# A change to a kernel

A Trainium2 kernel in raw Bass. Each change is traced through the code before it is run; then its result is given, and at the end why.

## The inputs

From the reference program:

~~~python
D_MODEL = 1024
BATCH = 1
SEQ = 2048
DEPTH = 1
MIX_WIDTH = D_MODEL
RWKV_WIDTH = MIX_WIDTH // 2
POOL_WIDTH = MIX_WIDTH - RWKV_WIDTH
HEAD_DIM = 64
RWKV_HEADS = RWKV_WIDTH // HEAD_DIM
DECAY_LORA = 64
AAA_LORA = 64
GATE_LORA = 128
POOL_WINDOWS = (2, 4, 8, 16)
POOL_GROUPS = len(POOL_WINDOWS)
POOL_GROUP_DIM = POOL_WIDTH // POOL_GROUPS
RWKV_COLS = 3 * RWKV_WIDTH + DECAY_LORA + AAA_LORA + GATE_LORA
IN_COLS = RWKV_COLS + POOL_WIDTH
RWKV_SPLITS = (RWKV_WIDTH, 2 * RWKV_WIDTH, 3 * RWKV_WIDTH,
               3 * RWKV_WIDTH + DECAY_LORA, 3 * RWKV_WIDTH + DECAY_LORA + AAA_LORA)
D_FF = 2816
CONV_WIDTH = 3
NORM_EPS = 1e-6
GN_EPS = 64e-5
kernel_name = 'hymba_rwkv7_pool_convffn'
_drawn_inputs = setup_inputs
def setup_inputs(seed: int = 0) -> dict:
    key = jax.random.key(seed)
    ks = jax.random.split(key, 24)
    n = lambda k, s: jax.random.normal(k, s, jnp.float32)
    L = DEPTH
    return {
        'x': n(ks[0], (BATCH, SEQ, D_MODEL)),
        'pre_mix_norm': 1.0 + 0.05 * n(ks[1], (L, D_MODEL)),
        'w_in': n(ks[2], (L, D_MODEL, IN_COLS)) * D_MODEL ** -0.5,
        'mu_shift': jax.random.uniform(ks[3], (L, RWKV_COLS), jnp.float32),
        'w0': -1.0 + 0.5 * n(ks[4], (L, RWKV_WIDTH)),
        'w_decay_up': n(ks[5], (L, DECAY_LORA, RWKV_WIDTH)) * 0.5 * DECAY_LORA ** -0.5,
        'a0': 0.1 * n(ks[6], (L, RWKV_WIDTH)),
        'w_aaa_up': n(ks[7], (L, AAA_LORA, RWKV_WIDTH)) * 0.5 * AAA_LORA ** -0.5,
        'w_gate_up': n(ks[8], (L, GATE_LORA, RWKV_WIDTH)) * GATE_LORA ** -0.5,
        'k_k': 0.85 + 0.05 * n(ks[9], (L, RWKV_WIDTH)),
        'k_a': 1.0 + 0.05 * n(ks[10], (L, RWKV_WIDTH)),
        'r_k': 0.1 * n(ks[11], (L, RWKV_HEADS, HEAD_DIM)),
        'ln_x_w': 1.0 + 0.05 * n(ks[12], (L, RWKV_WIDTH)),
        'ln_x_b': 0.01 * n(ks[13], (L, RWKV_WIDTH)),
        'w_pool': n(ks[14], (L, POOL_GROUPS, POOL_GROUP_DIM, POOL_GROUP_DIM)) * POOL_GROUP_DIM ** -0.5,
        'pool_scale': 1.0 + 0.05 * n(ks[15], (L, POOL_WIDTH)),
        'w_out': n(ks[16], (L, MIX_WIDTH, D_MODEL)) * MIX_WIDTH ** -0.5,
        'post_mix_norm': 1.0 + 0.05 * n(ks[17], (L, D_MODEL)),
        'pre_ffn_norm': 1.0 + 0.05 * n(ks[18], (L, D_MODEL)),
        'w_up': n(ks[19], (L, D_MODEL, 2 * D_FF)) * D_MODEL ** -0.5,
        'conv_w': n(ks[20], (L, CONV_WIDTH, 2 * D_FF)) * CONV_WIDTH ** -0.5,
        'conv_b': 0.01 * n(ks[21], (L, 2 * D_FF)),
        'w_down': n(ks[22], (L, D_FF, D_MODEL)) * D_FF ** -0.5,
        'post_ffn_norm': 1.0 + 0.05 * n(ks[23], (L, D_MODEL)),
    }
def setup_inputs(seed=0):
    import zlib
    import numpy as np
    out = dict(_drawn_inputs(seed))
    spreads = {}
    factors = {'k_k': 8.0, 'ln_x_b': 8.0, 'conv_b': 6.668}
    for name, (base, spread) in spreads.items():
        noise = np.random.default_rng([zlib.crc32(name.encode()), seed]).standard_normal(out[name].shape)
        drawn = base * np.exp(spread * noise) if base else spread * noise
        out[name] = jnp.asarray(drawn.astype(out[name].dtype))
    for name, factor in factors.items():
        out[name] = (out[name] * factor).astype(out[name].dtype)
    return out
~~~

## The kernel

This version passes the check below. Parts that the changes do not touch are left out, as marked.

~~~python
import math
from contextlib import ExitStack
import numpy as np
import concourse.bass as bass
from concourse import mybir
F32 = mybir.dt.float32
F32R = mybir.dt.float32r
ALU = mybir.AluOpType
ACT = mybir.ActivationFunctionType
AX = mybir.AxisListType
P = 128
D_MODEL, SEQ = 1024, 2048
# ... lines 13 to 19 left out
TB = 512
BLOCKS = SEQ // TB
TT = TB // P
KT = D_MODEL // P
# ... lines 24 to 28 left out
C = 32
SC = P
CH = SC // C
UNITS = PAIRS * CH
DBL = UNITS // 2
# ... lines 34 to 36 left out
CONSTS = {}
def _layout():
    at = 0
# ... lines 40 to 70 left out
def const_view(a, name):
    at, size, shape = CONSTS[name]
    v = a["consts"][:, at:at + size]
    return v.rearrange("p (a b) -> p a b", b=shape[1]) if len(shape) == 2 else v
class Steps:
    def __init__(self, eng, sem, base=0):
        self.eng, self.sem, self.base, self.n = eng, sem, base, 0
# ... lines 78 to 81 left out
    def wait(self, n=None):
# ... lines 83 to 86 left out
ONE = 1
# ... lines 88 to 97 left out
def phase_project(nc, a, scr):
    ctx, sems = ExitStack(), []
    with ctx:
        def sb(name, shape, dt=F32):
            return ctx.enter_context(nc.sbuf_tensor("p1_" + name, shape, dt))
        def sem(name):
            sems.append(ctx.enter_context(nc.semaphore("p1_" + name)))
            return sems[-1]
        xin = sb("xin", [P, TT, D_MODEL])
        hT_hi = sb("hT_hi", [P, KT, TB], F32R)
        hT_lo = sb("hT_lo", [P, KT, TB], F32R)
        w_raw = [sb(f"w_raw{i}", [P, KT, P]) for i in range(2)]
        w_hi = [sb(f"w_hi{i}", [P, KT, P], F32R) for i in range(2)]
        w_lo = [sb(f"w_lo{i}", [P, KT, P], F32R) for i in range(2)]
# ... lines 112 to 120 left out
        ident = sb("ident", [P, P])
# ... lines 122 to 134 left out
        ss = sb("ss", [P, TT])
        rstd = sb("rstd", [P, TT])
# ... lines 137 to 139 left out
        ptr = ctx.enter_context(nc.psum_tensor("p1_ptr", [P, 2, TB], F32))
        ppr = [ctx.enter_context(nc.psum_tensor(f"p1_ppr{i}", [P, TB], F32)) for i in range(2)]
        pm = ctx.enter_context(nc.psum_tensor("p1_pm", [P, 4, TB], F32))
        s_par = sem("params_loaded")
        s_const = sem("constants_built")
        s_x = [sem(f"x_loaded{t}") for t in range(TT)]
        s_xs = sem("x_scaled")
        s_ss = sem("sum_squares")
        s_sq = sem("rms_root")
        s_rs = sem("rms_recip")
        s_tr = sem("transposed")
        s_hh = sem("hT_hi_ready")
        s_ht = sem("hT_ready")
        s_w = [sem(f"w_loaded{i}") for i in range(2)]
        s_wh = sem("w_hi_ready")
        s_wl = sem("w_lo_ready")
# ... lines 156 to 176 left out
        s_at = sem("a_ready")
# ... lines 178 to 184 left out
        xv = a["x"][0].rearrange("(t p) d -> p t d", p=P)
# ... lines 186 to 196 left out
        def stages(i):
            if not isinstance(i, int):
# ... lines 199 to 202 left out
        credit(nc, sems)
        with nc.Block() as block:
            @block.sync
            def _(sp):
                def load_x(i):
                    for t in range(TT):
                        sp.dma_start(xin[:, t, :], xv[:, i * TT + t, :]).then_inc(s_x[t], 16)
                def load_w(n, f):
                    if not isinstance(n, int) or n >= 2:
                        sp.wait_ge(s_wh, ONE + n - 1)
                        sp.wait_ge(s_wl, ONE + n - 1)
                    sp.dma_start(w_raw[f % 2][:, :, :], wv[:, :, column(f):column(f) + P]).then_inc(s_w[f % 2], 16)
# ... lines 215 to 217 left out
                with nc.allow_non_contiguous_dma(reason="per-feature parameters, once"):
                    sp.dma_start(gain[:, :], a["pre_mix_norm"][0].rearrange("(t p) -> p t", p=P)).then_inc(s_par, 16)
                    for slot, start, tiles in ((LORA, 12 * P, 2), (R0, 0, 12)):
                        sp.dma_start(mu[:, slot:slot + tiles], a["mu_shift"][0, start:start + tiles * P].rearrange("(t p) -> p t", p=P)
                                     ).then_inc(s_par, 16)
                    for i, name in ((W0, "w0"), (A0, "a0"), (KKW, "k_k"), (KA, "k_a"), (PSC, "pool_scale")):
                        sp.dma_start(par[:, i, :], a[name][0].rearrange("(t p) -> p t", p=P)).then_inc(s_par, 16)
                    sp.dma_start(par[:, RK, :], a["r_k"][0].rearrange("h d -> (h d)").rearrange("(t p) -> p t", p=P)
                                 ).then_inc(s_par, 16)
                    for dst, key in ((ident[:, :], "ident"), (head_ones[:, :], "head_ones"), (reset[:, :], "reset"),
                                     (cinv[:, :, :], "cinv"), (head_sums[:, :, :], "head_sums")):
                        sp.dma_start(dst, const_view(a, key)).then_inc(s_par, 16)
                    sp.dma_start(head_spread[:, :, :], const_view(a, "head_spread")[0:2 * PAIRS]).then_inc(s_par, 16)
                    sp.dma_start(wlora[0:DECAY_LORA, :], a["w_decay_up"][0]).then_inc(s_par, 16)
                    sp.dma_start(wlora[DECAY_LORA:P, :], a["w_aaa_up"][0]).then_inc(s_par, 16)
                    sp.dma_start(wgate[:, :], a["w_gate_up"][0]).then_inc(s_par, 16)
                    sp.dma_start(wpool[:, :, :], a["w_pool"][0].rearrange("g c d -> c g d")).then_inc(s_par, 16)
# ... lines 235 to 251 left out
            def _(gp):
                nc.gpsimd.memset(eps[:, :], NORM_EPS)
                nc.gpsimd.memset(proj[:, :, TB:TB + HALO], 0.0).then_inc(s_const, 1)
                gp.wait_ge(s_const, ONE + 1)
                def low_w(n, f):
                    gp.wait_ge(s_wh, ONE + n + 1)
                    nc.gpsimd.tensor_tensor(w_lo[f % 2][:, :, :], w_raw[f % 2][:, :, :], w_hi[f % 2][:, :, :].bitcast(F32),
                                            ALU.subtract).then_inc(s_wl, 1)
                def diff(b, f):
                    if f == 0:
                        gp.wait_ge(s_store, ONE + b * (16 * STORES))
                    gp.wait_ge(s_prf, ONE + b * FT + f + 1)
                    nc.gpsimd.tensor_tensor(um[:, f, :], proj[:, f, HALO - 1:HALO - 1 + TB],
                                            proj[:, f, HALO:HALO + TB], ALU.subtract).then_inc(s_diff, 1)
# ... lines 266 to 282 left out
            def _(act):
                act.wait_ge(s_const, ONE + 1)
                def norm_squares(i):
                    if not isinstance(i, int) or i > 0:
                        act.wait_ge(s_ht, ONE + i * KT)
                    for t in range(TT):
                        act.wait_ge(s_x[t], ONE + i * 16 + 16)
                        if t or not isinstance(i, int) or i > 0:
                            act.wait_ge(s_ss, ONE + i * TT + t)
                        nc.scalar.activation(ptr[:, :, :].rearrange("p a t -> p (a t)"), xin[:, t, :], ACT.Square,
                                             accum_out=ss[:, t:t + 1]).then_inc(s_ss, 1)
                def norm_root(i):
                    act.wait_ge(s_ss, ONE + i * TT + TT)
                    nc.scalar.activation(rstd[:, :], ss[:, :], ACT.Sqrt, scale=1.0 / D_MODEL, bias=eps[:, 0:1]).then_inc(s_sq, 1)
                def norm_scale(i):
                    act.wait_ge(s_rs, ONE + i + 1)
                    for t in range(TT):
                        nc.scalar.activation(xin[:, t, :], xin[:, t, :], ACT.Copy, scale=rstd[:, t:t + 1]).then_inc(s_xs, 1)
                def high_w(n, f, blocks):
                    act.wait_ge(s_w[f % 2], ONE + blocks * (FT // 2 * 16) + (f // 2 + 1) * 16)
                    nc.scalar.activation(w_hi[f % 2][:, :, :], w_raw[f % 2][:, :, :], ACT.Copy).then_inc(s_wh, 1)
                def read_proj(i, f):
# ... lines 305 to 311 left out
                    nc.scalar.activation(proj[:, f, 0:HALO], proj[:, f, TB:TB + HALO], ACT.Copy).then_inc(s_halo, 1)
                    act.wait_ge(s_halo, ONE + n + 1)
                    nc.scalar.activation(proj[:, f, HALO:HALO + TB], ppr[f % 2][:, :], ACT.Copy).then_inc(s_prf, 1)
                def store(dst, src, b, done):
                    act.dma_start(scr[dst][:, :, bass.ds(b * TB, TB)], src).then_inc(done, 16)
# ... lines 317 to 332 left out
                def gates(b):
                    act.wait_ge(s_mm, ONE + b * MM + 3)
                    act.wait_ge(s_pstore, ONE + b * 16)
                    nc.scalar.activation(gate[:, :, :], pm[:, :, :], ACT.Copy).then_inc(s_mmr, 1)
# ... lines 337 to 340 left out
                def pool_out(b):
# ... lines 342 to 347 left out
                    act.dma_start(scr["mix"][:, PAIRS:2 * PAIRS, bass.ds(b * TB, TB)], gate[:, :, :]).then_inc(s_pstore, 16)
# ... lines 349 to 422 left out
            def _(dve):
# ... lines 424 to 436 left out
                def pool(b, st):
                    dve.wait_ge(s_store, ONE + b * (16 * STORES))
                    dve.wait_ge(s_at, ONE + b)
                    for g in range(PAIRS):
# ... lines 441 to 443 left out
                        src, dst, other = u, sA, sB
                        for l in range(g + 1):
# ... lines 446 to 449 left out
                            src, dst, other = dst, other, dst
# ... lines 451 to 518 left out
            def _(pe):
# ... lines 520 to 556 left out
                def body(i):
                    project, finish, more = stages(i)
                    if project:
                        pe.wait_ge(s_xs, ONE + i * TT + TT)
# ... lines 561 to 566 left out
                    for pair in range(FT // 2):
                        for f in (2 * pair, 2 * pair + 1):
# ... lines 569 to 571 left out
                            pe.wait_ge(s_wh, ONE + n + 1)
                            pe.wait_ge(s_wl, ONE + n + 1)
# ... lines 574 to 584 left out
def phase_recur(nc, a, scr):
    ctx, sems = ExitStack(), []
    with ctx:
        def sb(name, shape, dt=F32):
            return ctx.enter_context(nc.sbuf_tensor("p2_" + name, shape, dt))
        def sem(name):
            sems.append(ctx.enter_context(nc.semaphore("p2_" + name)))
            return sems[-1]
        H = HEAD_DIM
        LEVELS = 5
        N = SEQ // SC
        def two(name, shape):
            return [sb(f"{name}{i}", shape) for i in range(2)]
# ... lines 598 to 603 left out
        bk = two("bk", [P, PAIRS, CH, P])
        ab = two("ab", [P, PAIRS, CH // 2, P])
        vb = two("vb", [P, PAIRS, CH // 2, P])
        wr = two("wr", [P, PAIRS, CH, P])
        aab = two("aab", [P, DBL, P])
        aak = two("aak", [P, DBL, P])
        ark = two("ark", [P, UNITS, 2 * C])
        bkt = two("bkt", [P, UNITS, P])
        uv = two("uv", [P, PAIRS, CH, H])
# ... lines 613 to 618 stand in the diff
        vd = sb("vd", [P, DBL, H])
        z0 = sb("z0", [P, DBL, H])
# ... lines 621 to 624 left out
        y2 = sb("y2", [P, DBL, H])
        yb = sb("yb", [P, DBL, 2, H])
        stat = sb("stat", [P, 4, DBL])
# ... lines 628 to 630 left out
        ident = sb("ident", [P, P])
        ident2 = sb("ident2", [P, H])
        ident4 = sb("ident4", [P, C])
        strict = sb("strict", [P, C])
        causal = sb("causal", [P, C])
        levels = sb("levels", [P, LEVELS, C])
        rows = sb("rows", [P, 2 * C])
        hrow = sb("hrow", [P, 2])
        lnw = sb("lnw", [P, PAIRS])
        lnb = sb("lnb", [P, PAIRS])
        bank = ctx.enter_context(nc.psum_tensor("p2_bank", [P, 8, 512], F32))
        YB, SB, XB, GB, ROT = 0, 2, 3, 4, (6, 7)
        ybank = bank[:, YB:YB + 2, :].rearrange("p b (u v) -> p (b u) v", v=H)
        tcol = bank[:, XB, 0:DBL * C].rearrange("p (d s) -> p d s", s=C)
# ... lines 645 to 650 stand in the diff
        s_rb = sem("r_built")
        s_av = sem("a_v_built")
        s_gram = sem("gram_done")
        s_aab = sem("aab_masked")
# ... lines 655 to 660 stand in the diff
        s_xt = sem("x_transposed")
        s_full = [sem(f"turn_bank{b}_full") for b in ROT]
# ... lines 663 to 716 left out
        def job(i, name):
            _, a2, _, c = stages(i)
            t, before = TURN[name][0], 0
            for other in JOBS[:JOBS.index(name)]:
                if TURN[other][0] == t and (c if other == "y" else a2):
                    before += 1
            return t, turns(i)[t] + before
        credit(nc, sems)
# ... lines 725 to 737 stand in the diff
                        n = i + 2
                        tok = bass.ds(n * SC, SC)
# ... lines 740 to 742 left out
                            sp.wait_ge(s_rb, ONE + (i + 1) * 4)
                            sp.wait_ge(s_gram, ONE + i + 1)
# ... lines 745 to 750 stand in the diff
                        sp.wait_ge(s_mo, ONE + n)
                        for dst, key in ((bonus[:, :, :], "bonus"), (gate[:, :, :], "g")):
                            sp.dma_start(dst, scr[key][:, :, tok]).then_inc(s_in2, 16)
                        sp.wait_ge(s_mo, ONE + i)
                        sp.dma_start(scr["mix"][:, 0:PAIRS, tok], mo[:, :, :]).then_inc(s_mix, 16)
                iterations(nc.sync, body)
# ... lines 757 to 766 stand in the diff
                gp.wait_ge(s_const, ONE + 1)
                def body(i, p):
                    a1, a2, b, c = stages(i)
                    if c:
                        gp.wait_ge(s_yc, ONE + i)
                        yv = y[:].rearrange("p j c v -> p (j c) v")
                        nc.gpsimd.tensor_tensor(y2[:, :, :], yv, yv, ALU.mult).then_inc(s_sq, 1)
                    if a1:
                        n = i + 2
                        gp.wait_ge(s_in, ONE + n * 80 + 80)
                        if b:
                            t, k = job(i - 1, "bk3")
                            gp.wait_ge(s_full[t], ONE + k + 1)
                        if c:
                            gp.wait_ge(s_sq, ONE + i)
                        gp.sem_inc(s_go, 1)
# ... lines 783 to 790 left out
                    if c:
                        if a1:
                            gp.wait_ge(s_bk, ONE + i * 8 + 24)
                        gp.wait_ge(s_in2, ONE + i * 32)
                        t, k = job(i, "y")
                        gp.wait_ge(s_read[t], ONE + k + 1)
                        nc.gpsimd.tensor_tensor(mo[:, :, :], mo[:, :, :], bonus[:, :, :], ALU.add).then_inc(s_add, 1)
                        gp.wait_ge(s_add, ONE + i)
                        nc.gpsimd.tensor_tensor(mo[:, :, :], mo[:, :, :], gate[:, :, :], ALU.mult).then_inc(s_mo, 1)
                iterations(nc.gpsimd, body)
# ... lines 801 to 806 stand in the diff
                    q = 1 - p
                    def read(name, *copies):
                        t, k = job(i, name)
                        act.wait_ge(s_full[t], ONE + k + 1)
                        for out_ap, in_ap in copies:
                            last = nc.scalar.activation(out_ap, in_ap(bank[:, ROT[t], :]), ACT.Copy)
                        last.then_inc(s_read[t], 1)
                    def read_t1(l):
                        act.wait_ge(s_t1, ONE + (i + 1) * 4 + l)
                        nc.scalar.activation(t1[:, :, :], tcol, ACT.Copy).then_inc(s_t1r, 1)
                    def half(n):
# ... lines 818 to 838 left out
                    if a1:
                        n = i + 2
                        act.wait_ge(s_in, ONE + n * 80 + 80)
                        for e in range(2):
                            for h in range(2):
                                off = 64 * e + 32 * h
                                nc.scalar.activation(
                                    ab[p][64 * h:64 * h + 64, :, :, off:off + C],
                                    by_parity(ar[p][64 * h:64 * h + 64, 0, :, :].rearrange("p j (c t) -> p j c t", t=C), e),
                                    ACT.Copy).then_inc(s_av, 1)
                        for e in range(2):
                            for h in range(2):
                                off = 64 * (1 - e) + 32 * h
                                nc.scalar.activation(
                                    vb[p][64 * h:64 * h + 64, :, :, off:off + C],
                                    by_parity(vt[64 * h:64 * h + 64, :, :].rearrange("p j (c t) -> p j c t", t=C), e),
                                    ACT.Copy).then_inc(s_av, 1)
# ... lines 856 to 863 left out
                    if c:
                        t, k = job(i, "y")
                        act.wait_ge(s_full[t], ONE + k + 1)
                        act.wait_ge(s_mix, ONE + (i - 1) * 16)
                        for j in range(PAIRS):
                            last = nc.scalar.activation(mo[:, j, :], bank[:, ROT[t], j * SC:(j + 1) * SC], ACT.Identity,
                                                        scale=lnw[:, j:j + 1], bias=lnb[:, j:j + 1])
                        last.then_inc(s_read[t], 1)
                    if a2:
                        read("z0", (z0[:, :, :], half(H)))
                        for n in range(2):
                            read(f"w{n}", *((by_parity(wr[q][:, 2 * n:2 * n + 2, :, 64 * e:64 * e + 64], e),
                                             lambda v, e=e: v.rearrange("p (j c n) -> p j c n", j=2, n=P)[:, :, :, 64 * e:64 * e + 64])
                                            for e in range(2)))
                        read("z", (z[q][:, :, :, :], lambda v: v.rearrange("p (j c v) -> p j c v", j=PAIRS, v=H)))
# ... lines 879 to 884 stand in the diff
                def body(i, p):
                    a1, a2, b, c = stages(i)
                    q = 1 - p
# ... lines 888 to 895 stand in the diff
                        dve.wait_ge(s_xc, ONE + n)
                        for k in range(4):
                            r = slice(32 * k, 32 * k + 32)
                            last = nc.vector.transpose(xt[r, :, 32 * k:32 * k + 32], x[r, :, :])
                        last.then_inc(s_xt, 1)
# ... lines 901 to 906 left out
                    def advance(c4):
# ... lines 908 to 912 left out
                        nc.vector.tensor_tensor(state[:, :, :], sumst[:, :, :],
                                                pq[:, :, c4:c4 + 1].to_broadcast([P, PAIRS, H]), ALU.mult).then_inc(s_sn, 1)
                        dve.wait_ge(s_sn, ONE + n)
                    if b:
                        nc.vector.tensor_copy(pq[:, :, :], scr["pend"][:, :, bass.ds(i * CH, CH)]).then_inc(s_pq, 1)
# ... lines 918 to 924 left out
                    if c:
# ... lines 926 to 929 left out
                        nc.vector.tensor_scalar(stat[:, 0, :], stat[:, 0, :], -1.0 / H, None, ALU.mult).then_inc(s_gn, 1)
# ... lines 931 to 936 left out
                    if c:
                        dve.wait_ge(s_gn, ONE + g + 2)
                        nc.vector.tensor_tensor(yv, yv, stat[:, 0, :].unsqueeze(2).to_broadcast([P, DBL, H]), ALU.add).then_inc(s_yc, 1)
# ... lines 940 to 959 left out
                    if c:
                        dve.wait_ge(s_gn, ONE + g + 3)
                        nc.vector.tensor_tensor(yv, yv, stat[:, 3, :].unsqueeze(2).to_broadcast([P, DBL, H]), ALU.mult).then_inc(s_yc2, 1)
# ... lines 963 to 975 left out
                    if a1:
# ... lines 977 to 983 left out
                        last.then_inc(s_aab, 1)
                        for k in range(4):
                            e, r, col = 1 - k // 2, slice(32 * k, 32 * k + 32), 32 * ((k + 2) % 4)
                            m = strict[r, :].unsqueeze(1).unsqueeze(1).to_broadcast([32, PAIRS, CH // 2, C])
                            nc.vector.tensor_tensor(aak[p][r, :, col:col + 32].rearrange("p (j c) t -> p j c t", c=CH // 2),
                                                    by_parity(g[r, :, :, 0:C], e), m, ALU.mult)
# ... lines 990 to 992 left out
                        for k in range(4):
                            r = slice(32 * k, 32 * k + 32)
                            m = causal[r, :].unsqueeze(1).to_broadcast([32, UNITS, C])
                            last = nc.vector.tensor_tensor(ark[p][r, :, 32 * (k % 2):32 * (k % 2) + 32], g2[r, :, C:2 * C], m, ALU.mult)
                        last.then_inc(s_gr, 1)
                iterations(nc.vector, body)
# ... lines 999 to 1004 stand in the diff
                    q = 1 - p
                    def turn(name, matmul, count):
                        t, k = job(i, name)
                        pe.wait_ge(s_read[t], ONE + k)
# ... lines 1009 to 1019 stand in the diff
                            last = nc.tensor.matmul(tcol[:, d, :], aab[q][:, d, :], x[:, d, :], start=True, stop=True)
                        last.then_inc(s_t1, 1)
                    def x_product(l):
                        pe.wait_ge(s_t1r, ONE + (i + 1) * 4 + l)
                        pe.wait_ge(s_xt, ONE + (i + 1) * LEVELS + l)
                        for d in range(DBL):
                            last = nc.tensor.matmul(xcol[:, d, :], xt[:, d, :], t1[:, d, :], start=True, stop=True)
                        last.then_inc(s_x2, 1)
# ... lines 1028 to 1047 left out
                    def grams(n):
# ... lines 1049 to 1051 left out
                        for j in range(2 * n, 2 * n + 2):
                            for u in range(CH):
                                k = (j - 2 * n) * CH + u
                                last = nc.tensor.matmul(bank[:, GB + n, k * 64:(k + 1) * 64], bk[p][:, j, u, :],
# ... lines 1056 to 1058 left out
                    if b:
                        pe.wait_ge(s_yr, ONE + i)
# ... lines 1061 to 1067 stand in the diff
                    if b:
                        pe.wait_ge(s_rb, ONE + i * 4 + 4)
                        t, k = job(i - 1, "w1")
# ... lines 1071 to 1116 left out
                    if a2:
                        turn("z0", lambda o, d: nc.tensor.matmul(o[:, d * H:(d + 1) * H], aak[q][:, d, :], vd[:, d, :], start=True, stop=True), DBL)
                        pe.wait_ge(s_xt, ONE + (i + 2) * LEVELS)
# ... lines 1120 to 1124 left out
                        turn("z", lambda o, d: nc.tensor.matmul(o[:, d * H:(d + 1) * H], xt[:, d, :], z0[:, d, :], start=True, stop=True), DBL)
                iterations(nc.tensor, body)
def phase_mix_out(nc, a, scr):
    ctx, sems = ExitStack(), []
    with ctx:
        def sb(name, shape, dt=F32):
            return ctx.enter_context(nc.sbuf_tensor("p3_" + name, shape, dt))
        def two(name, shape, dt=F32):
            return [sb(f"{name}{i}", shape, dt) for i in range(2)]
        def sem(name):
            sems.append(ctx.enter_context(nc.semaphore("p3_" + name)))
# ... lines 1136 to 1142 stand in the diff
        m_hi = two("m_hi", [P, KT, P], F32R)
        m_lo = two("m_lo", [P, KT, P], F32R)
        x = two("x", [P, D_MODEL])
        hs = two("hs", [P, D_MODEL])
        xs = two("xs", [P, D_MODEL])
        sq = two("sq", [P, D_MODEL])
# ... lines 1149 to 1151 left out
        gpost = sb("gpost", [P, D_MODEL])
# ... lines 1153 to 1155 left out
        eps = sb("eps", [P, 1])
        ident = sb("ident", [P, P])
# ... lines 1158 to 1166 stand in the diff
        s_ml = sem("mix_lo_ready")
        s_op = sem("out_proj_done")
# ... lines 1169 to 1172 left out
        s_x2 = sem("x_updated")
# ... lines 1174 to 1181 left out
        xv = a["x"][0].rearrange("(t p) d -> t p d", p=P)
# ... lines 1183 to 1190 left out
        def later(t):
            return not isinstance(t, int) or t > 1
        credit(nc, sems)
        with nc.Block() as block:
# ... lines 1195 to 1204 stand in the diff
                        with nc.allow_non_contiguous_dma(reason="per-feature parameters, once"):
                            sp.dma_start(gain[:, :], a["pre_ffn_norm"][0].rearrange("(t p) -> p t", p=P)).then_inc(s_par, 16)
                        sp.dma_start(gpost[:, :], a["post_mix_norm"][0].partition_broadcast(P)).then_inc(s_par, 16)
                        sp.dma_start(ident[:, :], const_view(a, "ident")).then_inc(s_par, 16)
                def body(t, p):
                    if later(t):
                        sp.wait_ge(s_mh, ONE + t - 1)
                        sp.wait_ge(s_ml, ONE + t - 1)
                        sp.dma_start(m_raw[p][:, :, :], scr["mix"][:, :, bass.ds(t * P, P)]).then_inc(s_m[p], 16)
# ... lines 1214 to 1216 left out
                    sp.dma_start(x[p][:, :], xv[bass.ds(t, 1), :, :].rearrange("t p d -> p (t d)")).then_inc(s_x[p], 16)
# ... lines 1218 to 1221 left out
                    sp.wait_ge(s_sl[p], ONE + N * 8)
            @block.gpsimd
# ... lines 1224 to 1231 stand in the diff
                def low_h(t, p):
                    gp.wait_ge(s_hh, ONE + t + 1)
                    if later(t):
                        gp.wait_ge(s_sl[p], ONE + (t - p) * 8)
                    nc.gpsimd.tensor_tensor(h_lo[p][:, :, :], h[p][:, :, :], h_hi[p][:, :, :].bitcast(F32), ALU.subtract).then_inc(s_hl, 1)
                def body(t, p):
                    if not isinstance(t, int) or t < N - 2:
                        gp.wait_ge(s_mh, ONE + t + 3)
                        nc.gpsimd.tensor_tensor(m_lo[p][:, :, :], m_raw[p][:, :, :], m_hi[p][:, :, :].bitcast(F32), ALU.subtract).then_inc(s_ml, 1)
                    if not isinstance(t, int) or t > 0:
# ... lines 1242 to 1245 left out
            def _(act):
                def high_m(t, p):
# ... lines 1248 to 1250 left out
                    nc.scalar.activation(m_hi[p][:, :, :], m_raw[p][:, :, :], ACT.Copy).then_inc(s_mh, 1)
                def high_h(t, p):
# ... lines 1253 to 1255 left out
                    nc.scalar.activation(h_hi[p][:, :, :], h[p][:, :, :], ACT.Copy).then_inc(s_hh, 1)
                    act.wait_ge(s_hh, ONE + t + 1)
                    act.dma_start(scr["h_hi"][:, :, bass.ds(t * P, P)], h_hi[p][:, :, :].bitcast(F32)).then_inc(s_sh[p], 16)
                def store_low(t, p):
# ... lines 1260 to 1267 stand in the diff
                def body(t, p):
                    act.wait_ge(s_op, ONE + t + 1)
# ... lines 1270 to 1274 left out
                    nc.scalar.activation(rt[p][:, 0:1], ss[p][:, 0:1], ACT.Sqrt, scale=1.0 / D_MODEL, bias=eps[:, 0:1]).then_inc(s_rt, 1)
                    if not isinstance(t, int) or t < N - 2:
                        high_m(t + 2, p)
                    act.wait_ge(s_x2, ONE + t + 1)
                    nc.scalar.activation(sq[p][:, :], x[p][:, :], ACT.Square, accum_out=ss[p][:, 1:2]).then_inc(s_sq, 1)
                    act.wait_ge(s_sq, ONE + t * 2 + 2)
                    nc.scalar.activation(rt[p][:, 1:2], ss[p][:, 1:2], ACT.Sqrt, scale=1.0 / D_MODEL, bias=eps[:, 0:1]).then_inc(s_rt, 1)
# ... lines 1282 to 1284 left out
                    nc.scalar.activation(xs[p][:, :], x[p][:, :], ACT.Copy, scale=rt[p][:, 3:4]).then_inc(s_xs, 1)
                    act.dma_start(scr["x2"][:, bass.ds(t, 1), :], x[p][:, :].rearrange("p (t d) -> p t d", t=1)).then_inc(s_sx[p], 16)
                    if later(t):
                        store_low(t - 2, p)
                    if not isinstance(t, int) or t > 0:
                        high_h(t - 1, 1 - p)
                tiles(nc.scalar, body)
                high_h(N - 1, 1)
                store_low(N - 2, 0)
# ... lines 1294 to 1299 stand in the diff
                    if later(t):
                        dve.wait_ge(s_hh, ONE + t - 1)
                        dve.wait_ge(s_hl, ONE + t - 1)
                    nc.vector.tensor_tensor(h[p][:, :, :], bank[:, 4 + 2 * p:6 + 2 * p, :].rearrange("p b (k t) -> p (b k) t", t=P),
                                            gain[:, :].unsqueeze(2).to_broadcast([P, KT, P]), ALU.mult).then_inc(s_h, 1)
                def body(t, p):
# ... lines 1306 to 1308 left out
                    nc.vector.scalar_tensor_tensor(hs[p][:, :], bank[:, 2 * p:2 * p + 2, :].rearrange("p b d -> p (b d)"), rt[p][:, 2:3],
                                                   gpost[:, :], ALU.mult, ALU.mult).then_inc(s_nm, 1)
                    dve.wait_ge(s_nm, ONE + t + 1)
                    dve.wait_ge(s_x[p], ONE + (t - p) * 8 + 16)
                    nc.vector.tensor_tensor(x[p][:, :], x[p][:, :], hs[p][:, :], ALU.add).then_inc(s_x2, 1)
# ... lines 1314 to 1320 left out
            def _(pe):
                pe.wait_ge(s_par, ONE + 48)
                def transposes(t, p):
# ... lines 1324 to 1326 left out
                    for k in range(KT):
                        last = nc.tensor.transpose(bank[:, 4 + 2 * p + k // 4, (k % 4) * P:(k % 4 + 1) * P], xs[p][:, k * P:(k + 1) * P], ident[:, :])
                    last.then_inc(s_tr, 1)
                def body(t, p):
# ... lines 1331 to 1333 left out
                        pe.wait_ge(s_nm, ONE + t - 1)
# ... lines 1335 to 1341 stand in the diff
                    last.then_inc(s_op, 1)
                    if not isinstance(t, int) or t > 0:
# ... lines 1344 to 1346 left out
def phase_ffn(nc, a, scr, out):
    ctx, sems = ExitStack(), []
    with ctx:
        def sb(name, shape, dt=F32):
            return ctx.enter_context(nc.sbuf_tensor("p4_" + name, shape, dt))
        def two(name, shape, dt=F32):
            return [sb(f"{name}{i}", shape, dt) for i in range(2)]
        def sem(name):
            sems.append(ctx.enter_context(nc.semaphore("p4_" + name)))
            return sems[-1]
        HALF = D_MODEL // TB
# ... lines 1358 to 1383 left out
        ident = acc[:, 1, 0:P]
        bank = ctx.enter_context(nc.psum_tensor("p4_bank", [P, 8, 512], F32))
        cw_bank = bank[:, 4, 0:TAPS * 2 * FF].rearrange("p (t s f) -> p s f t", s=2, f=FF)
        s_par = sem("params_loaded")
# ... lines 1388 to 1390 left out
        s_h = [[sem(f"h_loaded{i}{half}") for half in range(2)] for i in range(2)]
        s_x = sem("x_loaded")
# ... lines 1393 to 1426 left out
        def at(b, g, s):
# ... lines 1428 to 1441 left out
        with nc.Block() as block:
# ... lines 1443 to 1579 left out
            def _(dve):
# ... lines 1581 to 1603 left out
                def add_down(bg, banks):
# ... lines 1605 to 1608 left out
                    for n in banks:
                        c = g * BANKS + (b * GROUPS * BANKS + n)
                        dve.wait_ge(s_db, ONE + c + 1)
                        dst = acc[:, n // HALF, (n % HALF) * TB:(n % HALF + 1) * TB]
# ... lines 1613 to 1724 left out
~~~

## The check

Each version is built for the chip and then run in the instruction-level simulator with its race detector on. The run must end, and the outputs must be finite and agree with the reference within bounds. A version can fail by a data race, a semaphore race, a deadlock, NaN or inf, wrong values, a read of memory that it has not written, or a refusal by the build. The simulator fills memory that was never written with NaN and refuses most reads of bytes that still belong to an earlier tile.

## Change 1, to the kernel above

~~~diff
--- before.py
+++ after.py
@@ -613,6 +613,7 @@
         z = two("zz", [P, PAIRS, CH // 2, H])
         x = sb("x", [P, DBL, C])
         xm = sb("xm", [P, DBL, C])
+        at = sb("at", [P, DBL, C])
         xt = sb("xt", [P, DBL, P])
         t1 = sb("t1", [P, DBL, C])
         atm = sb("atm", [P, DBL, P])
@@ -645,6 +646,7 @@
         xcol = bank[:, XB, DBL * C:2 * DBL * C].rearrange("p (d s) -> p d s", s=C)
         s_par = sem("params_loaded")
         s_const = sem("zeros_written")
+        s_zb = sem("blocks_zeroed")
         s_in = sem("inputs_loaded")
         s_in2 = sem("bonus_gate_loaded")
         s_bk = sem("bk_built")
@@ -655,6 +657,7 @@
         s_gr = sem("gram_read")
         s_t1 = sem("t1_done")
         s_t1r = sem("t1_read")
+        s_at = sem("aab_turned")
         s_x2 = sem("x_product")
         s_xm = sem("x_product_masked")
         s_xc = sem("x_updated")
@@ -725,13 +728,6 @@
         with nc.Block() as block:
             @block.sync
             def _(sp):
-                with nc.allow_non_contiguous_dma(reason="per-feature parameters, once"):
-                    for dst, name in ((lnw, "ln_x_w"), (lnb, "ln_x_b")):
-                        sp.dma_start(dst[:, :], a[name][0].rearrange("(t p) -> p t", p=P)).then_inc(s_par, 16)
-                    for dst, key in ((ident[:, :], "ident"), (ident2[:, :], "ident2"), (ident4[:, :], "ident4"),
-                                     (strict[:, :], "strict"), (causal[:, :], "causal"), (levels[:, :, :], "levels"),
-                                     (rows[:, :], "rows_to_tokens"), (hrow[:, :], "head_rows")):
-                        sp.dma_start(dst, const_view(a, key)).then_inc(s_par, 16)
                 def body(i, p):
                     a1, a2, b, c = stages(i)
                     if a1:
@@ -745,6 +741,14 @@
                         for dst, key in ((bt[:, :, :], "bt"), (kt[:, :, :], "kt"), (ar[p][:, 0, :, :], "at"),
                                          (ar[p][:, 1, :, :], "rt"), (vt[:, :, :], "v")):
                             sp.dma_start(dst, scr[key][:, :, tok]).then_inc(s_in, 16)
+                    if isinstance(i, int) and i == -2:
+                        with nc.allow_non_contiguous_dma(reason="per-feature parameters, once"):
+                            for dst, name in ((lnw, "ln_x_w"), (lnb, "ln_x_b")):
+                                sp.dma_start(dst[:, :], a[name][0].rearrange("(t p) -> p t", p=P)).then_inc(s_par, 16)
+                            for dst, key in ((ident[:, :], "ident"), (ident2[:, :], "ident2"), (ident4[:, :], "ident4"),
+                                             (strict[:, :], "strict"), (causal[:, :], "causal"), (levels[:, :, :], "levels"),
+                                             (rows[:, :], "rows_to_tokens"), (hrow[:, :], "head_rows")):
+                                sp.dma_start(dst, const_view(a, key)).then_inc(s_par, 16)
                     if c:
                         n = i - 1
                         tok = bass.ds(n * SC, SC)
@@ -757,10 +761,8 @@
                 sp.wait_ge(s_mix, ONE + 16 * N)
             @block.gpsimd
             def _(gp):
-                for m in (bk, wr, ab, vb, aab, aak, ark):
-                    for i in range(2):
-                        nc.gpsimd.memset(m[i][:], 0.0)
-                nc.gpsimd.memset(xt[:, :, :], 0.0)
+                for i in range(2):
+                    nc.gpsimd.memset(bk[i][:], 0.0)
                 nc.gpsimd.memset(zeros[:, :], 0.0)
                 nc.gpsimd.memset(geps[:, :], GN_EPS)
                 nc.gpsimd.memset(state[:, :, :], 0.0).then_inc(s_const, 1)
@@ -801,6 +803,7 @@
             @block.scalar
             def _(act):
                 act.wait_ge(s_const, ONE + 1)
+                act.wait_ge(s_zb, ONE + 1)
                 act.wait_ge(s_par, ONE + 160)
                 def body(i, p):
                     a1, a2, b, c = stages(i)
@@ -879,6 +882,15 @@
                 iterations(nc.scalar, body)
             @block.vector
             def _(dve):
+                for m in (ab, vb):
+                    for i in range(2):
+                        last = nc.vector.memset(m[i][:], 0.0)
+                last.then_inc(s_zb, 1)
+                for m in (aab, aak, ark, wr):
+                    for i in range(2):
+                        nc.vector.memset(m[i][:], 0.0)
+                nc.vector.memset(xt[:, :, :], 0.0).then_inc(s_zb, 1)
+                dve.wait_ge(s_zb, ONE + 2)
                 dve.wait_ge(s_par, ONE + 160)
                 dve.wait_ge(s_const, ONE + 1)
                 yv = y[:].rearrange("p j c v -> p (j c) v")
@@ -888,8 +900,17 @@
                     def inverse(l):
                         m = levels[:, l, :].unsqueeze(1).to_broadcast([P, DBL, C])
                         n = (i + 1) * LEVELS + l + 1
-                        dve.wait_ge(s_x2, ONE + n)
-                        nc.vector.tensor_tensor(xm[:, :, :], xcol, m, ALU.mult).then_inc(s_xm, 1)
+                        if l == 0:
+                            dve.wait_ge(s_aab, ONE + i + 2)
+                            for k in range(4):
+                                r = slice(32 * k, 32 * k + 32)
+                                last = nc.vector.transpose(at[r, :, :], aab[q][r, :, 32 * k:32 * k + 32])
+                            last.then_inc(s_at, 1)
+                            dve.wait_ge(s_at, ONE + i + 2)
+                            nc.vector.tensor_tensor(xm[:, :, :], at[:, :, :], m, ALU.mult).then_inc(s_xm, 1)
+                        else:
+                            dve.wait_ge(s_x2, ONE + (i + 1) * (LEVELS - 1) + l)
+                            nc.vector.tensor_tensor(xm[:, :, :], xcol, m, ALU.mult).then_inc(s_xm, 1)
                         base = x[:, :, :] if l else ident4[:, :].unsqueeze(1).to_broadcast([P, DBL, C])
                         dve.wait_ge(s_xm, ONE + n)
                         nc.vector.tensor_tensor(x[:, :, :], xm[:, :, :], base, ALU.add).then_inc(s_xc, 1)
@@ -999,6 +1020,7 @@
             @block.tensor
             def _(pe):
                 pe.wait_ge(s_const, ONE + 1)
+                pe.wait_ge(s_zb, ONE + 2)
                 pe.wait_ge(s_par, ONE + 160)
                 def body(i, p):
                     a1, a2, b, c = stages(i)
@@ -1009,11 +1031,6 @@
                         for n in range(count):
                             last = matmul(bank[:, ROT[t], :], n)
                         last.then_inc(s_full[t], 1)
-                    def first_x():
-                        pe.wait_ge(s_aab, ONE + i + 2)
-                        for d in range(DBL):
-                            last = nc.tensor.matmul(xcol[:, d, :], aab[q][:, d, :], ident4[:, :], start=True, stop=True)
-                        last.then_inc(s_x2, 1)
                     def t1_product(l):
                         pe.wait_ge(s_xc, ONE + (i + 1) * LEVELS + l)
                         for d in range(DBL):
@@ -1061,7 +1078,6 @@
                         for n in range(2):
                             nc.tensor.matmul(bank[:, YB + n, :], zeros[:, 0:P], zeros[:, P:P + 512], start=True, stop=True)
                     if a2:
-                        first_x()
                         pe.wait_ge(s_av, ONE + i * 8 + 16)
                         turn("v", lambda o, d: nc.tensor.matmul(o[:, d * H:(d + 1) * H], vb[q][:, d // 2, d % 2, :], ident2[:, :],
                                                                 start=True, stop=True), DBL)
@@ -1136,7 +1152,7 @@
             return sems[-1]
         N = SEQ // P
         HALF = D_MODEL // TB
-        w_raw = two("w_raw", [P, D_MODEL])
+        w_raw = sb("w_raw", [P, KT, D_MODEL])
         w_hi = sb("w_hi", [P, KT, D_MODEL], F32R)
         w_lo = sb("w_lo", [P, KT, D_MODEL], F32R)
         m_raw = two("m_raw", [P, KT, P])
@@ -1158,9 +1174,10 @@
         bank = ctx.enter_context(nc.psum_tensor("p3_bank", [P, 8, 512], F32))
         s_par = sem("params_loaded")
         s_const = sem("eps_written")
-        s_w = [sem(f"w_loaded{i}") for i in range(2)]
+        s_w = [sem(f"w_loaded{k}") for k in range(KT)]
         s_wh = sem("w_hi_ready")
-        s_wl = sem("w_lo_ready")
+        s_wl = sem("w_lo_even_ready")
+        s_wo = sem("w_lo_odd_ready")
         s_m = [sem(f"mix_loaded{i}") for i in range(2)]
         s_x = [sem(f"x_loaded{i}") for i in range(2)]
         s_mh = sem("mix_hi_ready")
@@ -1195,10 +1212,7 @@
             @block.sync
             def _(sp):
                 for k in range(KT):
-                    if k >= 2:
-                        sp.wait_ge(s_wh, ONE + k - 1)
-                        sp.wait_ge(s_wl, ONE + k - 1)
-                    sp.dma_start(w_raw[k % 2][:, :], a["w_out"][0, k * P:(k + 1) * P, :]).then_inc(s_w[k % 2], 16)
+                    sp.dma_start(w_raw[:, k, :], a["w_out"][0, k * P:(k + 1) * P, :]).then_inc(s_w[k], 16)
                     if k < 2:
                         sp.dma_start(m_raw[k][:, :, :], scr["mix"][:, :, k * P:(k + 1) * P]).then_inc(s_m[k], 16)
                     if k == 0:
@@ -1224,8 +1238,9 @@
             def _(gp):
                 nc.gpsimd.memset(eps[:, :], NORM_EPS).then_inc(s_const, 1)
                 for k in range(KT):
-                    gp.wait_ge(s_wh, ONE + k + 1)
-                    nc.gpsimd.tensor_tensor(w_lo[:, k, :], w_raw[k % 2][:, :], w_hi[:, k, :].bitcast(F32), ALU.subtract).then_inc(s_wl, 1)
+                    if k % 2 == 0:
+                        gp.wait_ge(s_wh, ONE + k + 1)
+                        nc.gpsimd.tensor_tensor(w_lo[:, k, :], w_raw[:, k, :], w_hi[:, k, :].bitcast(F32), ALU.subtract).then_inc(s_wl, 1)
                     if k < 2:
                         gp.wait_ge(s_mh, ONE + k + 1)
                         nc.gpsimd.tensor_tensor(m_lo[k][:, :, :], m_raw[k][:, :, :], m_hi[k][:, :, :].bitcast(F32), ALU.subtract).then_inc(s_ml, 1)
@@ -1260,8 +1275,8 @@
                     act.wait_ge(s_hl, ONE + t + 1)
                     act.dma_start(scr["h_lo"][:, :, bass.ds(t * P, P)], h_lo[p][:, :, :].bitcast(F32)).then_inc(s_sl[p], 16)
                 for k in range(KT):
-                    act.wait_ge(s_w[k % 2], ONE + (k // 2) * 16 + 16)
-                    nc.scalar.activation(w_hi[:, k, :], w_raw[k % 2][:, :], ACT.Copy).then_inc(s_wh, 1)
+                    act.wait_ge(s_w[k], ONE + 16)
+                    nc.scalar.activation(w_hi[:, k, :], w_raw[:, k, :], ACT.Copy).then_inc(s_wh, 1)
                     if k < 2:
                         high_m(k, k)
                 act.wait_ge(s_const, ONE + 1)
@@ -1294,6 +1309,9 @@
                 store_low(N - 1, 1)
             @block.vector
             def _(dve):
+                for k in range(1, KT, 2):
+                    dve.wait_ge(s_wh, ONE + k + 1)
+                    nc.vector.tensor_tensor(w_lo[:, k, :], w_raw[:, k, :], w_hi[:, k, :].bitcast(F32), ALU.subtract).then_inc(s_wo, 1)
                 dve.wait_ge(s_par, ONE + 48)
                 def turn(t, p):
                     dve.wait_ge(s_tr, ONE + t + 1)
@@ -1335,7 +1353,7 @@
                     for k in range(KT):
                         if isinstance(t, int) and t == 0:
                             pe.wait_ge(s_wh, ONE + k + 1)
-                            pe.wait_ge(s_wl, ONE + k + 1)
+                            pe.wait_ge(s_wo if k % 2 else s_wl, ONE + k // 2 + 1)
                         for n in range(HALF):
                             last = split_matmul(nc, bank[:, 2 * p + n, :], m_hi[p][:, k, :], m_lo[p][:, k, :],
                                                 w_hi[:, k, n * TB:(n + 1) * TB], w_lo[:, k, n * TB:(n + 1) * TB], k == 0, k == KT - 1)
~~~

### Trace

1. Hunks in order.
 - Phase 2 adds `at` [P, 8, 32] (1 KiB per partition), `s_zb` and `s_at`.
 - Parameter DMAs move behind the first input DMAs in sync's `body(-2)`.
 - GpSimd keeps the `bk`, `zeros`, `geps` and `state` memsets. VectorE takes `ab`, `vb`, then `aab`, `aak`, `ark`, `wr`, `xt`.
 - ACT waits `s_zb` ONE+1; DVE and PE wait ONE+2.
 - `inverse(0)` reads a DVE transpose of `aab[q]` instead of `xcol`, and later levels wait four `s_x2` counts per iteration.
 - `first_x` and its call leave PE.
 - Phase 3: `w_raw` becomes [P, 8, 1024], `s_w` has eight semaphores, and odd `w_lo` slices move to DVE with `s_wo`.

2. `at` values. The removed matmul gave `aab[:, d, :].T @ ident4`. With four stacked 32x32 identities and a block-diagonal `aab`, out[32k+j, s] = aab[32k+s, d, 32k+j]. The transpose of `aab[q][r, :, 32k:32k+32]` into `at[r, :, :]` gives that same element, per 32x32 block. The DVE transpose handles exactly 32x32 blocks by the Trainium skill's vector page. The mask lines for `aab` are left out, but `aab.T @ x` followed by `xt.T @ t1` composes per 32-row block only for a block-diagonal `aab`. Shapes are [32, 8, 32] on both sides, as in the existing `xt` transpose. Values hold.

3. Counts. At i=-1, l=0, `s_aab` ONE+1 is met by the masks of i=-2, and `s_at` ONE+1 by the last of four transposes. At l=1..4 the waits are ONE+1..ONE+4, and four `x_product` calls raise `s_x2`. At i=0 they are ONE+5..ONE+8. At i=6 the first is 7*4+1 = 29, after 28 earlier counts. `xm` follows a wait on `s_at`, so the same-engine read after write is covered. `s_xm`, `s_xc` and `s_xt` still count five per iteration.

4. Does PE lose its order with `aab`? `first_x` held `pe.wait_ge(s_aab, ONE + i + 2)`. Now `t1_product(1)` waits `s_xc` ONE+(i+1)*5+1, raised by DVE after its own `s_aab` wait. The chain closes the read of `aab[q]`.

5. What else did `first_x` order? It gave DVE its `s_x2` wait before level 0. PE runs in program order, so the old wait at iteration i proved that all PE work of iteration i-1 was over. That work ends with `turn("z", ... xt[:, d, :], z0[:, d, :])`, a read of `xt`. Level 0 of iteration i then writes `xt` through `nc.vector.transpose(xt[r, :, 32k:32k+32], x[r, :, :])`. Its new waits are `s_aab`, `s_at`, `s_xm` and `s_xc`, every one raised by DVE itself. None speaks of PE.

6. First pair of trips. At i=-1, DVE finishes level 4 and raises `s_xt` to ONE+5. PE waits `s_xt` ONE+(i+2)*5 = ONE+5, then runs the later turns up to `z`, which also needs ACT's copy of `z0`. DVE meanwhile does masks for n=1. The gram products that those masks read stand before the printed final `a2` block on PE, or in a left-out line of it; a gram result is not an event raised after `z`. At i=0, DVE copies `pq` and reaches level 0. Its transpose, multiply, add and `xt` write need nothing from the `z` turn of i=-1. So DVE can overwrite `xt` while PE reads it for `z`. A middle trip, i=6 against 5, has the same shape.

7. Can another wait close it? DVE's `advance` needs PE's recurrence products of iteration i, issued after `z` of i-1, so an `advance` before `inverse(0)` would order it. The calls stand in left-out lines (918 to 924 and later). On PE, `first_x` stood before the `if b: pe.wait_ge(s_rb, ...)` work, which matches a DVE order with level 0 first, but this is not shown. The printed waits do not order the pair. The order of `xcol` is unaffected: `x_product(1)` waits `s_xt`, raised after DVE's previous read.

8. Rewrites of `aab` and `x`. `aab[q]` is rewritten at iteration i+1, after DVE's level-4 wait on all four `s_x2` counts, each after PE's `t1_product` in queue order. `x` at level 0 of the next trip is behind the same wait. Both are safe; only `xt`, read after the last `x_product`, is exposed.

9. Zero fills. DVE raises `s_zb` after `vb[1]` and after `xt`. ACT's printed `ab` and `vb` writes follow ONE+1. ACT's writes to `wr[q]` follow PE's `w` turns, and PE waits ONE+2. `aab`, `aak` and `ark` are written by DVE after its own ONE+2. The `r_built` writer (`s_rb`) is left out; if ACT writes `wr` in its first trip, ONE+1 would not cover `wr`'s memset. That remains unseen. `bk` is still zeroed and built on the GpSimd side.

10. Parameter DMAs. `body(-2)` must be unrolled, since `stages` drops `a2` there. Ten DMAs raise `s_par` by 160. Sync needs nothing from a parameter-waiting engine before them on that first trip, so no cycle appears. `ident4` is still read as `base` after DVE's `s_par` wait.

11. Phase 3. `w_raw[:, k, :]` is loaded once under `s_w[k]`, so no reuse wait is needed. ACT waits ONE+16 for each k. DVE handles k=1,3,5,7 after `s_wh` ONE+k+1, which follows ACT's copy and hence the load. PE at k=0 waits `s_wl` ONE+1, at k=1 `s_wo` ONE+1, at k=6 `s_wl` ONE+4, at k=7 `s_wo` ONE+4. Counts match. DVE's two inputs both start at partition 0 in SBUF, and `w_lo` is in SBUF, so the subtract is legal. DVE's early waits depend only on ACT and loads, with no loop back.

12. Space. Phase 3 grows by 24 KiB. Weights are 96 KiB, `m_*` 24, the `x`, `hs`, `xs`, `sq` pairs 32, `gpost` 4, and an inferred `h` family 24: near 181 KiB against about 208. Part of the list is left out, but the margin is wide. Phase 2 grows by 1 KiB; its full total cannot be formed.

13. Weighing. Values, counts, phase 3 and the parameter move hold. The riskiest access is DVE's level-0 write of `xt` at i=0 against PE's `z` read at i=-1. The removed PE-to-DVE handoff ordered it and no printed line replaces it; a left-out `advance` ahead of level 0 could. A second, weaker exposure is `wr`'s memset against the unseen `r_built` writer. Both would appear as a data race, which is the forecast, with real room for a pass.

Verdict before the run: it fails with a data race (chance of passing: 45 in 100).

### Result

The version failed with a data race.

~~~text
RaceCondition: Single-core race (core 0)
WRITE(p2_xt) without proper synchronization with prior op READ(p2_xt) which is PE instruction #2113, but this WRITE is only synchronized with PE instructions through #2096.
Prior Instruction I-5722 :  PE Matmult wait:S[p2_turn_bank7_read]>=5 out=[dt.float32@p2_bank_set+3584:[[4096, 128], [1, 64]]] in=[dt.float32@p2_z0_set:[[512, 128], [1, 64]], dt.float32@p2_xt_set:[[1024, 128], [1, 128]]] start_tensor_calc=True stop_tensor_calc=True tile_size=(128, 128) tile_position=(0, 0) 
Current Instruction I-4842 : DVE StreamTranspose wait:S[p2_x_updated]>=7 out=[dt.float32@p2_xt_set:[[1024, 32], [128, 8], [1, 32]]] in=[dt.float32@p2_x_set:[[256, 32], [1, 256]]] 
~~~

## Trying a fix

Step 6 found it: PE I-5722 is the first `z` matmul at i=-1, and DVE I-4842, waiting `p2_x_updated` >= 7, writes `xt` at i=0, level 0. A repair must supply that turn's completion before level 0.

~~~diff
--- before.py
+++ after.py
@@ -902,4 +902,7 @@
                         n = (i + 1) * LEVELS + l + 1
                         if l == 0:
+                            if b:
+                                t, k = job(i - 1, "z")
+                                dve.wait_ge(s_full[t], ONE + k + 1)
                             dve.wait_ge(s_aab, ONE + i + 2)
                             for k in range(4):
~~~

`z` is PE's last printed turn of a trip, so its `s_full` count restores the handoff that `first_x` gave DVE. At i=0, k=4 from the message gives a wait for 6. The old order already held DVE behind `z`, so a new cycle is unlikely. The risks are the left-out `turns` arithmetic for `i - 1` in the rolled loop, and a hidden second race, such as `wr`'s memset or phase 3; a pass is the more likely. Chance of passing: 82 in 100.

The patched version stopped with an error in the simulator.

~~~text
RuntimeError: Attempt to update semaphore #145 p4_tile_ready but uncleared and last updated by p1_dve_step
~~~

### A second try, on top of the first

The first fault no longer shows: the run reaches phase 4, whose `p4_tile_ready` is given #145, a number last updated by `p1_dve_step` and never cleared. Likely numbers rotate through the phases, and `credit` clears nothing. Change 1 set this off with nine more semaphores: `s_zb` and `s_at` in phase 2, six more `s_w` and `s_wo` in phase 3, so phase 4 reaches phase 1's numbers. A repair must return the total to its old value. `s_at` can count on `s_zb`, both raised by DVE alone; `s_wl` on `s_const`, both raised by GpSimd alone; one `s_w` serves if sync waits for four loads before issuing four more. That is one more in phase 2 and one fewer in phase 3.

~~~diff
--- before.py
+++ after.py
@@ -658,5 +658,4 @@
         s_t1 = sem("t1_done")
         s_t1r = sem("t1_read")
-        s_at = sem("aab_turned")
         s_x2 = sem("x_product")
         s_xm = sem("x_product_masked")
@@ -909,6 +908,6 @@
                                 r = slice(32 * k, 32 * k + 32)
                                 last = nc.vector.transpose(at[r, :, :], aab[q][r, :, 32 * k:32 * k + 32])
-                            last.then_inc(s_at, 1)
-                            dve.wait_ge(s_at, ONE + i + 2)
+                            last.then_inc(s_zb, 1)
+                            dve.wait_ge(s_zb, ONE + i + 4)
                             nc.vector.tensor_tensor(xm[:, :, :], at[:, :, :], m, ALU.mult).then_inc(s_xm, 1)
                         else:
@@ -1178,7 +1177,6 @@
         s_par = sem("params_loaded")
         s_const = sem("eps_written")
-        s_w = [sem(f"w_loaded{k}") for k in range(KT)]
+        s_w = sem("w_loaded")
         s_wh = sem("w_hi_ready")
-        s_wl = sem("w_lo_even_ready")
         s_wo = sem("w_lo_odd_ready")
         s_m = [sem(f"mix_loaded{i}") for i in range(2)]
@@ -1216,5 +1214,7 @@
             def _(sp):
                 for k in range(KT):
-                    sp.dma_start(w_raw[:, k, :], a["w_out"][0, k * P:(k + 1) * P, :]).then_inc(s_w[k], 16)
+                    if k == 4:
+                        sp.wait_ge(s_w, ONE + 64)
+                    sp.dma_start(w_raw[:, k, :], a["w_out"][0, k * P:(k + 1) * P, :]).then_inc(s_w, 16)
                     if k < 2:
                         sp.dma_start(m_raw[k][:, :, :], scr["mix"][:, :, k * P:(k + 1) * P]).then_inc(s_m[k], 16)
@@ -1244,5 +1244,5 @@
                     if k % 2 == 0:
                         gp.wait_ge(s_wh, ONE + k + 1)
-                        nc.gpsimd.tensor_tensor(w_lo[:, k, :], w_raw[:, k, :], w_hi[:, k, :].bitcast(F32), ALU.subtract).then_inc(s_wl, 1)
+                        nc.gpsimd.tensor_tensor(w_lo[:, k, :], w_raw[:, k, :], w_hi[:, k, :].bitcast(F32), ALU.subtract).then_inc(s_const, 1)
                     if k < 2:
                         gp.wait_ge(s_mh, ONE + k + 1)
@@ -1279,5 +1279,5 @@
                     act.dma_start(scr["h_lo"][:, :, bass.ds(t * P, P)], h_lo[p][:, :, :].bitcast(F32)).then_inc(s_sl[p], 16)
                 for k in range(KT):
-                    act.wait_ge(s_w[k], ONE + 16)
+                    act.wait_ge(s_w, ONE + (k // 4 + 1) * 64)
                     nc.scalar.activation(w_hi[:, k, :], w_raw[:, k, :], ACT.Copy).then_inc(s_wh, 1)
                     if k < 2:
@@ -1357,5 +1357,5 @@
                         if isinstance(t, int) and t == 0:
                             pe.wait_ge(s_wh, ONE + k + 1)
-                            pe.wait_ge(s_wo if k % 2 else s_wl, ONE + k // 2 + 1)
+                            pe.wait_ge(s_wo if k % 2 else s_const, ONE + k // 2 + 2 - k % 2)
                         for n in range(HALF):
                             last = split_matmul(nc, bank[:, 2 * p + n, :], m_hi[p][:, k, :], m_lo[p][:, k, :],
~~~

The total equals the passing kernel's, so phase 4 likely gets its old numbers. `s_zb` reaches ONE+3 at i=-1, as the wait asks. `s_const` holds one count for `eps` and four for `w_lo`, ending at ONE+5 for k=6. The second four `s_w` loads follow sync's wait for 64. The risks are a left-out use of a removed name, another rule of number allocation, and a late fault in phase 4; a pass is likely. Chance of passing: 85 in 100.

The patched version passed the check.

The result confirms both patches together; the version was not run on a chip. It cures the race: DVE now waits for the turn that reads `xt`. The first try's "must supply ... before level 0" is too strict: the message names only the write of `xt`, and the transpose into `at`, the mask and the add ahead of it do not touch `xt`. The second patch also removes the reuse that stopped the run, though number rotation was guessed, and `credit` was guessed from left-out lines. No run shows that a repair "must return the total to its old value". Phase 3 gives up per-slice load waits: ACT's copies start after four slices.

## Why change 1 failed

The deciding rule comes from the skill's overview: engines are ordered only by semaphores, and unsynchronised access to the same memory is a real hazard. Before the change, level 0's `s_x2` wait protected `xt`: `first_x` stood behind the previous `z` turn on PE, and the Trainium skill's TensorE page says that matmuls complete in program order. A chip could compute `z` from a partly overwritten `xt`; that is not run.

The second fault's rule comes from the simulator's message: a semaphore number that passes to a new name while counts of the old name stand uncleared has to be cleared before it is updated. If numbers rotate through the phases, names added in phases 2 and 3 can decide which number phase 4 receives. The kernel's smaller total had likely kept this pair apart; how the numbers are given out is not shown.

The trace in hindsight. The forecast was right, by the real cause. Steps 5 and 6 decided it: the lost `s_x2` wait, and `xt` rewritten at i=0 against the `z` read of i=-1.

Step 7 rested on left-out calls of `advance`; the message settles that none ordered this pair. Step 9's doubt about `wr` against the `r_built` writer also rested on left-out lines. The patched version keeps those memsets and waits and passes, so the check finds no race there. Step 10 guessed at `stages`, and step 12 inferred the `h` family; the passing build bears out that space sufficed.

Step 1 lists the new semaphores, but no step totals them over the phases. Step 13's claim that phase 3 holds was therefore too broad: its waits matched, yet its eight `s_w` and `s_wo` likely helped to bring on the second fault, which the race had hidden.

To carry over. When a producer block on one engine is deleted, list every earlier access of that engine that its increment also proved complete. Then find or add a wait for each buffer among them that the consumer overwrites next, such as `xt` after `first_x` went, or reads after that engine wrote it. When semaphores are added, total them over all phases as well, and see that a number that is reused is cleared first.
